# A change to a kernel

A Trainium2 kernel in Tile. Each change is traced through the code before it is run; then its result is given, and at the end why.

## The inputs

From the reference program:

~~~python
D_MODEL = 1024
BATCH = 1
SEQ = 256
DEPTH = 2
GRID_W = 64
CTX_LEN = 256
N_FOURIER_GROUPS = 4
FOURIER_GROUP = 128
FOURIER_WIDTH = N_FOURIER_GROUPS * FOURIER_GROUP
N_Q_HEADS = 8
N_KV_HEADS = 2
HEAD_DIM = 64
GROUP = N_Q_HEADS // N_KV_HEADS
ATTN_WIDTH = N_Q_HEADS * HEAD_DIM
KV_WIDTH = N_KV_HEADS * HEAD_DIM
WINDOW = 128
BLOCK = 128
ROPE_BASE = 10000.0
OFF_Q = FOURIER_WIDTH
OFF_K = OFF_Q + ATTN_WIDTH
OFF_V = OFF_K + KV_WIDTH
OFF_G = OFF_V + KV_WIDTH
IN_WIDTH = OFF_G + 2 * D_MODEL
D_FF_DENSE = 2816
N_EXPERTS = 8
TOP_K = 2
D_FF_EXPERT = 3584
N_DENSE = (DEPTH + 1) // 2
N_MOE = DEPTH // 2
N_MOD = 6
EPS = 1e-6
NEG = -1e30
kernel_name = "hybrid_fourier_swa_moe_dit"
_drawn_inputs = setup_inputs
def setup_inputs(seed: int = 0) -> dict:
    key = jax.random.key(seed)
    ks = jax.random.split(key, 21)
    f32 = jnp.float32
    nrm = lambda k, shp, s: jax.random.normal(k, shp, f32) * s
    D = D_MODEL
    return {
        "x": nrm(ks[0], (BATCH, SEQ, D), 1.0),
        "c": nrm(ks[1], (BATCH, D), 1.0),
        "ctx": nrm(ks[2], (BATCH, CTX_LEN, D), 1.0),
        "c_ctx": nrm(ks[3], (D,), 1.0),
        "w_mod": nrm(ks[4], (DEPTH, D, N_MOD * D), 0.5 * D ** -0.5),
        "b_mod": nrm(ks[5], (DEPTH, N_MOD * D), 0.02),
        "norm1_g": 1.0 + nrm(ks[6], (DEPTH, D), 0.02),
        "norm2_g": 1.0 + nrm(ks[7], (DEPTH, D), 0.02),
        "w_in": nrm(ks[8], (DEPTH, D, IN_WIDTH), D ** -0.5),
        "sink": nrm(ks[9], (DEPTH, N_Q_HEADS), 0.5),
        "w_fourier": nrm(ks[10], (DEPTH, FOURIER_WIDTH, D), FOURIER_WIDTH ** -0.5),
        "w_attn": nrm(ks[11], (DEPTH, ATTN_WIDTH, D), ATTN_WIDTH ** -0.5),
        "w_out": nrm(ks[12], (DEPTH, D, D), D ** -0.5),
        "w_gate_d": nrm(ks[13], (N_DENSE, D, D_FF_DENSE), D ** -0.5),
        "w_up_d": nrm(ks[14], (N_DENSE, D, D_FF_DENSE), D ** -0.5),
        "w_down_d": nrm(ks[15], (N_DENSE, D_FF_DENSE, D), D_FF_DENSE ** -0.5),
        "w_router": nrm(ks[16], (N_MOE, D, N_EXPERTS), D ** -0.5),
        "w_gate_e": nrm(ks[17], (N_MOE, N_EXPERTS, D, D_FF_EXPERT), D ** -0.5),
        "w_up_e": nrm(ks[18], (N_MOE, N_EXPERTS, D, D_FF_EXPERT), D ** -0.5),
        "w_down_e": nrm(ks[19], (N_MOE, N_EXPERTS, D_FF_EXPERT, D), D_FF_EXPERT ** -0.5),
        "final_g": 1.0 + nrm(ks[20], (D,), 0.02),
    }
def setup_inputs(seed=0):
    import zlib
    import numpy as np
    out = dict(_drawn_inputs(seed))
    spreads = {}
    factors = {'ctx': 2.942, 'norm1_g': 5.73, 'norm2_g': 4.626, 'sink': 8.0, 'final_g': 2.944}
    for name, (base, spread) in spreads.items():
        noise = np.random.default_rng([zlib.crc32(name.encode()), seed]).standard_normal(out[name].shape)
        drawn = base * np.exp(spread * noise) if base else spread * noise
        out[name] = __import__('jax').numpy.asarray(drawn.astype(out[name].dtype))
    for name, factor in factors.items():
        out[name] = (out[name] * factor).astype(out[name].dtype)
    return out
~~~

## The kernel

This version passes the check below. Parts that the changes do not touch are left out, as marked.

~~~python
import itertools
from contextlib import ExitStack
import numpy as np
import concourse.bass as bass
import concourse.tile as tile
from concourse import mybir
from concourse._compat import with_exitstack
from concourse.masks import make_identity
F32 = mybir.dt.float32
F32R = mybir.dt.float32r
I32 = mybir.dt.int32
AF = mybir.ActivationFunctionType
OP = mybir.AluOpType
AX = mybir.AxisListType
PSUM = bass.MemoryType.PSUM
D = 1024
KC = D // 128
# ... lines 18 to 58 left out
N_HLB = 5
NT_ = 3
NTAB = 2 * 256 + 256 + 1024
def ap_of(t, off, pat):
    return bass.AP(tensor=t.tensor, offset=t.offset + off, ap=pat)
@with_exitstack
def hybrid_kernel(ctx, tc, x, c, ctx_in, c_ctx, w_mod, b_mod, norm1_g, norm2_g, w_in, sink, w_fourier,
                  w_attn, w_out, w_gate_d, w_up_d, w_down_d, w_router, w_gate_e, w_up_e, w_down_e,
                  final_g, tabs, out, dbg=None):
    nc = tc.nc
    V, A, P_, G, S = nc.vector, nc.scalar, nc.tensor, nc.gpsimd, nc.sync
    dbg = dbg or {}
    def dump(name, ap):
        if name in dbg:
            S.dma_start(dbg[name], ap)
    const = ctx.enter_context(tc.tile_pool(name="const", bufs=1))
# ... lines 75 to 82 left out
    def step(q):
        while bgq[q]:
# ... lines 85 to 87 left out
            except StopIteration:
                bgq[q].pop(0)
# ... lines 90 to 101 left out
    def need(l, unit):
        while done.get((l, unit)) is None and step("mod"):
            pass
    class Stream:
        def __init__(self, units, hlp, look, raw_ahead):
# ... lines 107 to 116 left out
            for _ in range(raw_ahead):
                self.load()
        def load(self):
            if self.loaded == len(self.units):
                return
            n, parts = self.units[self.loaded]
            pool, tag = next(self.slots)
            t = pool.tile([128, 8, 256], F32, name="raw", tag=tag)
            k0 = 0
            for ap, nk in parts:
                S.dma_start(t[:, k0:k0 + nk, :], ap)
                k0 += nk
            self.raw[self.loaded] = t
            self.loaded += 1
        def split(self):
# ... lines 132 to 138 left out
            lo = self.hlp.tile([128, 8, 128], F32R, name="wl", tag="wl")
            A.activation(h[:, :n, :], src, AF.Copy)
            self.limb[i] = (h, lo)
            self.split_n += 1
            self.owed = lambda: V.tensor_tensor(lo[:, :n, :], src, h[:, :n, :].bitcast(F32), op=OP.subtract)
        def low(self):
            if self.owed is None:
# ... lines 146 to 149 left out
            if k == 1:
                del self.raw[ui]
                self.load()
# ... lines 153 to 156 left out
        def take(self):
            while self.split_n <= self.next:
                self.split()
            if self.split_n == self.next + 1:
                self.low()
            r = self.limb.pop(self.next)
            self.next += 1
            return r
    def wcols(w, off_rows, n, c0, width):
        return ap_of(w, off_rows * width + c0, [[width, 128], [128 * width, n], [1, 256]])
    def mm3(stream, ps, wh, wl, ks, acts, start=True, stop=True):
# ... lines 168 to 174 left out
        stream.ahead()
    cvec = const.tile([128, KC, 2], F32, name="cvec")
    cld = const.tile([128, 2, KC], F32, name="cld")
    S.dma_start(cld[:, 0, :], ap_of(c, 0, [[KC, 128], [1, KC]]))
    S.dma_start(cld[:, 1, :], ap_of(c_ctx, 0, [[KC, 128], [1, KC]]))
# ... lines 180 to 182 left out
    G.memset(ones, 1.0)
    one_col = const.tile([128, 15], F32, name="one_col")
    G.memset(one_col, 0.0)
    G.memset(one_col[:, 7:8], 1.0)
    mhalf = const.tile([128, 4], F32, name="mhalf")
    G.memset(mhalf, -0.5)
    A.activation(cvec.rearrange("p k v -> p v k"), cld, AF.Silu)
    xT = const.tile([128, KC, T2], F32, name="xT")
    mod = [const.tile([128, 48, 2], F32, name=f"mod{l}") for l in range(2)]
    cols = const.tile([128, 128], F32, name="cols")
    A1 = const.tile([128, KC, 2], F32, name="A1")
    A2 = const.tile([128, KC, 2], F32, name="A2")
    ga = const.tile([128, KC, 2], F32, name="ga")
    sink_b = const.tile([128, 16], F32, name="sink_b")
# ... lines 197 to 203 left out
    def adaln_units(ps_pool, todo, raw_at, nraw, acc_at, nacc, queue, rows=None, may=None):
        total, first, nv0 = sum(t[2] for t in todo), todo[0], todo[0][2]
        gathered = [0, None]
        def finish(l, u, nv, acc):
            if rows:
                while may and not may():
                    yield
                if gathered[1] is None:
# ... lines 212 to 218 left out
                if gathered[0] == total:
                    rw = rows()
                    A.activation(rw[:total, :], ps[:total, :], AF.Copy)
                    yield
                    nu = len(todo)
                    pt = ps_pool.tile([128, 4, nu, nv], F32, name="psm", tag="t", bufs=NT_)
                    for ct in range(4):
                        P_.transpose(pt[:, ct].rearrange("p u v -> p (u v)"),
                                     rw[:total, ct * 128:(ct + 1) * 128], ident[:total, :total])
# ... lines 228 to 236 left out
            ps = ps_pool.tile([128, 4, 2], F32, name="psm", tag="t", bufs=NT_)
# ... lines 238 to 246 left out
        def load(i):
            l, u, nv = todo[i // 8]
            r = raw_at(i)
            queue.dma_start(r, ap_of(w_mod, l * D * NMOD * D + (i % 8) * NMOD * D + u * 512,
                                 [[KC * NMOD * D, 128], [1, 512]]))
            return r
        late = []
        raws = [load(i) for i in range(nraw)]
        yield
        for i in range(8 * len(todo)):
# ... lines 257 to 259 left out
            r = raws.pop(0)
            for v in range(nv):
                s = cvec[:, kc, v:v + 1]
                if kc == 0:
                    V.tensor_scalar(acc[v], r, s, None, op0=OP.mult)
                else:
                    V.scalar_tensor_tensor(acc[v], r, s, acc[v], op0=OP.mult, op1=OP.add)
                yield
            if i + nraw < 8 * len(todo):
                raws.append(load(i + nraw))
# ... lines 270 to 277 left out
            if late and kc == 1:
                yield from finish(*late.pop(0))
        yield
        while late:
            yield from finish(*late.pop(0))
    def scale_cols(dst, l, chunk, gcol, nv):
        V.scalar_tensor_tensor(dst[:, :, :nv], mod[l][:, chunk * 8:chunk * 8 + 8, :nv], 1.0,
                               gcol[:, :, None].to_broadcast([128, 8, nv]), op0=OP.add, op1=OP.mult)
    def gate_cols(l, chunk, factor, nv):
        V.tensor_scalar(ga[:, :, :nv], mod[l][:, chunk * 8:chunk * 8 + 8, :nv], factor, None, op0=OP.mult)
    def make_rstd(src, t0, nt):
        sl = slice(t0, t0 + nt)
        V.tensor_scalar(v4[:, sl], src, 1.0 / D, EPS, op0=OP.mult, op1=OP.add)
        G.tensor_tensor(rstd[:, sl], v4[:, sl], mhalf[:, sl], op=OP.pow)
    def sum_squares(ch, ssum, q, lo, hi):
        if ch == 0:
            A.activation(ssum[:, lo:hi], xT[:, ch, lo:hi], AF.Square)
            return
        A.activation(q, xT[:, ch, lo:hi], AF.Square)
        V.tensor_tensor(ssum[:, lo:hi], ssum[:, lo:hi], q, op=OP.add)
    def stats(ssum, v, ps_pool):
        ps = ps_pool.tile([128, 2], F32, name="pst", tag="t", bufs=NT_)
# ... lines 300 to 303 left out
    class Norm:
        def __init__(self, scale, shift, ring, dg, ps_pool, limbs=None, keep=None, tb=NT_):
            self.scale, self.shift, self.ring, self.dg = scale, shift, ring, dg
            self.limbs, self.keep, self.t, self.n = limbs, keep, {}, 0
            self.psb = ps_pool.tile([128, 512], F32, name="psb", tag="t", bufs=tb)
        def begin(self, v):
            dg = self.dg[:, 2 * v:2 * v + 2, :]
            V.tensor_tensor(dg, ident[:, None, :].to_broadcast([128, 2, 128]),
                            rstd[:, 2 * v:2 * v + 2, None].to_broadcast([128, 2, 128]), op=OP.mult)
            P_.matmul(self.psb[:, v * 256:(v + 1) * 256], ones, dg.rearrange("p t i -> p (t i)"),
# ... lines 314 to 316 left out
        def a(self, ch, v):
            if ch >= KC:
# ... lines 319 to 323 left out
            if self.keep is not None:
                V.scalar_tensor_tensor(t, xT[:, ch, sl], self.scale[:, ch, v:v + 1], self.psb[:, sl],
                                       op0=OP.mult, op1=OP.mult)
                return
            V.tensor_tensor(t, xT[:, ch, sl], self.psb[:, sl], op=OP.mult)
            G.tensor_scalar(t2, t, self.scale[:, ch, v:v + 1], self.shift[:, ch, v:v + 1],
                            op0=OP.mult, op1=OP.add)
        def chunk(self, ch, v):
            self.a(ch + 2, v)
            sl = slice(v * 256, (v + 1) * 256)
            t, t2 = self.t.pop((ch, v))
            if self.keep is not None:
                A.activation(self.keep[:, ch, :], t, AF.Identity, bias=self.shift[:, ch, v:v + 1])
                return
            hh, hl = self.limbs
# ... lines 339 to 341 left out
    def two(n, nk, acts):
        w = [stream.take(), stream.take()]
        ps = [psA.tile([128, 512], F32, name="psp", tag="mm", bufs=3) for _ in range(2)]
        for k in range(nk):
# ... lines 346 to 351 left out
            if k == nk // 2:
                stream.low()
        stream.ahead()
        return ps
    def tail(nk, acts, done_with, hooks):
        w = [stream.take() for _ in range(3)]
        ps = [psA.tile([128, 512], F32, name="psp", tag="mm", bufs=3) for _ in range(3)]
        n = 0
        for v in range(2):
            sl = slice(v * 256, (v + 1) * 256)
            for i, (wh, wl) in enumerate(w):
                for k in range(nk):
# ... lines 364 to 367 left out
                    for f in hooks.get((v, i, k), ()):
# ... lines 369 to 373 left out
    def pair(stream, psA, hh, hl, norm=None, hooks={}):
        w = [stream.take(), stream.take()]
        ps = [psA.tile([128, 512], F32, name="psp", tag="mm", bufs=3) for _ in range(2)]
        for v in range(2) if norm else (None,):
            sl = slice(v * 256, (v + 1) * 256) if norm else slice(0, T2)
            for k in range(KC):
                if norm:
                    norm.chunk(k, v)
                for f in hooks.get((v, k), ()):
                    f()
                if k >= 6 and v != 0 and stream.split_n < len(stream.halves):
                    stream.split()
# ... lines 386 to 388 left out
                for p, (wh, wl) in zip(ps, w):
                    P_.matmul(p[:, sl], wh[:, k, :], hl[:, k, sl], start=False, stop=(k == KC - 1))
        stream.low()
        return ps
    def attention(l, nt, sb, ps_pool, QS, QS_at, KK, VV, o_out, prog):
# ... lines 394 to 397 left out
        def ready(i):
            return i >= len(items) or QS_at.get(2 * items[i][0] + items[i][2], 1 << 30) <= ticks[0]
        def scores(i):
# ... lines 401 to 416 left out
            snk = sink_b[:, l * 8 + h:l * 8 + h + 1]
            V.tensor_scalar(st[:, 1:2], st[:, 0:1], snk, -1.0, op0=OP.max, op1=OP.mult)
# ... lines 419 to 428 left out
        def divide(i):
# ... lines 430 to 434 left out
            V.tensor_scalar(p[:, :n], p[:, :n], st[:, 5:6], None, op0=OP.mult)
        def flip(i):
# ... lines 437 to 441 left out
            hi, lo = PT[j, t]
            pt = ps_pool.tile([128, 4, 128], F32, name="ptr", tag="t", bufs=NT_)
            p = Pt.pop(i)[0]
            for k in range(nk):
                P_.transpose(pt[:, k, :], p[:, k * 128:(k + 1) * 128], ident)
            A.activation(hi[:, :nk, a, :], pt[:, :nk, :], AF.Copy)
            rest.append(lambda: V.tensor_tensor(lo[:, :nk, a, :], pt[:, :nk, :], hi[:, :nk, a, :].bitcast(F32),
                                                op=OP.subtract))
        def values(j, t):
            k0, k1 = keys(t)
            nk = (k1 - k0) // 128
            hi, lo = PT.pop((j, t))
            po = ps_pool.tile([128, 256], F32, name="po", tag="t", bufs=NT_)
            for k in range(nk):
                for src in (hi, lo):
                    P_.matmul(po, VV[:, k0 // 128 + k, j // 2, :], src[:, k, :, :].rearrange("p a q -> p (a q)"),
                              start=(k == 0 and src is hi), stop=(k == nk - 1 and src is lo))
# ... lines 459 to 461 left out
            A.activation(half, po[64:128, :], AF.Copy)
# ... lines 463 to 466 left out
            if t == nt - 1:
                r = o32.pop(j)[:, :nt * 128]
                A.activation(o_out[:, 0, j, :], r, AF.Copy)
# ... lines 470 to 478 left out
        for i, (j, t, a) in enumerate(items):
# ... lines 480 to 483 left out
            if rest:
                rest.pop()()
# ... lines 486 to 492 left out
        rest.pop()()
# ... lines 494 to 497 left out
    def fourier_first(streams, sb, ps_pool, u, nab):
        r = []
        for s in range(streams):
            ps = ps_pool.tile([128, 2, 256], F32, name="psab", tag="mm", bufs=3)
            for k in range(2):
                t0 = s * 256 + k * 128
                P_.matmul(ps[:, k, :], u[:, t0:t0 + 128], four_c, start=True, stop=True)
            ab = sb.tile([128, 2, 256], F32, name="ab", tag="ab", bufs=nab)
            A.activation(ab, ps, AF.Copy)
# ... lines 507 to 509 left out
    def fourier_second(abs_, g, ps_pool, f_out):
        for s, ab in enumerate(abs_):
# ... lines 512 to 517 left out
            A.activation(f_out[:, 0, g, sl], ps, AF.Copy)
            V.tensor_tensor(f_out[:, 1, g, sl], ps, f_out[:, 0, g, sl].bitcast(F32), op=OP.subtract)
    def mixer_units(l):
        base = l * D * IN_W
        def win(c0):
            return (8, [(ap_of(w_in, base + c0, [[IN_W, 128], [128 * IN_W, 8], [1, 256]]), 8)])
        def sq(w, rows, c0):
            return ap_of(w, l * rows * D + c0, [[D, 128], [128 * D, rows // 128], [1, 256]])
# ... lines 526 to 535 left out
    def dense_units():
        us = []
        for a, b in PARTS:
            for j in range(a, b, 2):
                for w in (w_gate_d, w_up_d):
                    us.append((8, [(ap_of(w, j * 128, [[FF_D, 128], [128 * FF_D, 8], [1, 256]]), 8)]))
            for f2 in range(4):
                us.append((b - a, [(ap_of(w_down_d, a * 128 * D + f2 * 256,
                                          [[D, 128], [128 * D, b - a], [1, 256]]), b - a)]))
        return us
    tabp = A_st.enter_context(tc.tile_pool(name="tabp", bufs=1))
    four_c = tabp.tile([128, 256], F32, name="four_c")
    masks = tabp.tile([128, 2, 128], F32R, name="masks")
    ident_r = tabp.tile([128, 128], F32R, name="ident_r")
    tab = []
    def load_tab():
        tab.clear()
        for i, o_ in enumerate((0, 768, 1280)):
            tab.append(tabp.tile([128, 512], F32, name=f"tab{i}", tag="tab", bufs=3))
            S.dma_start(tab[i], ap_of(tabs, o_, [[NTAB, 128], [1, 512]]))
    rope = lambda i: tab[0][:, i * 256:(i + 1) * 256]
    four_t = lambda a, k: tab[1 + a][:, k * 256:(k + 1) * 256]
    hlp = A_st.enter_context(tc.tile_pool(name="hl", bufs=4))
    rA = A_st.enter_context(tc.tile_pool(name="rA", bufs=2))
    hh0 = rA.tile([128, KC, T2], F32R, name="hh", tag="r16")
    hl0 = rA.tile([128, KC, T2], F32R, name="hl", tag="r16")
    psA = A_st.enter_context(tc.tile_pool(name="psA", bufs=2, space=PSUM))
    with ExitStack() as st:
        ld = st.enter_context(tc.tile_pool(name="ld", bufs=1))
        rows = ld.tile([128, 128], F32, name="rows")
        mraw, part, hx, xin, early, early_w = {}, {}, {}, {}, [], []
        big = lambda nm: ld.tile([128, 2048], F32, name=nm, tag="big", bufs=4)
        def mload(c):
            mraw[c] = big("mraw").rearrange("p (k n) -> p k n", k=8)
            for i in range(2):
                S.dma_start(mraw[c][:, :, i * 128:(i + 1) * 128],
                            ap_of(w_mod, i * D + c * 128, [[KC * NMOD * D, 128], [NMOD * D, 8], [1, 128]]))
        def xload(s):
            src = (x, ctx_in)[s]
            xin[s] = big("xin").rearrange("p (t n) -> p t n", t=2)
            S.dma_start(xin[s], ap_of(src, 0, [[D, 128], [128 * D, 2], [1, D]]))
        tx = ld.tile([128, KC, T2], F32, name="tx")
        c4 = ld.tile([128, KC, 4], F32R, name="c4")
        A.activation(c4[:, :, 0:2], cvec, AF.Copy)
        V.tensor_tensor(c4[:, :, 2:4], cvec, c4[:, :, 0:2].bitcast(F32), op=OP.subtract)
        both = ld.tile([4, 2], F32, name="both")
        V.tensor_tensor(both, ident[0:4, 0:2], ident[0:4, 2:4], op=OP.add)
# ... lines 583 to 601 stand in the diff
            to_mod(c, pc)
        def on_dve(c, k0=0, k1=8):
            if k0 == 0:
                part[c] = [ld.tile([128, 256], F32, name="acc", tag=f"acc{v}", bufs=1) for v in range(2)]
            for kc in range(k0, k1):
                for v in range(2):
                    sc, acc = cvec[:, kc, v:v + 1], part[c][v]
                    if kc == 0:
                        V.tensor_scalar(acc, mraw[c][:, kc, :], sc, None, op0=OP.mult)
                    else:
                        V.scalar_tensor_tensor(acc, mraw[c][:, kc, :], sc, acc, op0=OP.mult, op1=OP.add)
        def dve_cols(c):
            pc = psA.tile([128, 2, 2], F32, name="psm", tag="t", bufs=NT_)
            for i in range(2):
                for v in range(2):
                    P_.matmul(pc[:, i, v:v + 1], part[c][v][:, i * 128:(i + 1) * 128], ones[:, 0:1],
                              start=True, stop=True)
            to_mod(c, pc)
        def to_mod(c, pc):
            for i in range(2):
                j = i * 8 + c
                V.tensor_tensor(mod[0][:, j, :], pc[:, i, :], bcol(0)[:, j:j + 1].to_broadcast([128, 2]), op=OP.add)
            V.scalar_tensor_tensor(A1[:, c, :], mod[0][:, 8 + c, :], 1.0, g1col(0)[:, c:c + 1].to_broadcast([128, 2]),
                                   op0=OP.add, op1=OP.mult)
        def x_in(s):
            for t in range(2):
                junk = tx[:, 2 * t:2 * t + 2, :].rearrange("p a b -> p (a b)")
                A.activation(junk, xin[s][:, t, :], AF.Square, accum_out=ss4[:, 2 * s + t:2 * s + t + 1])
                for q in range(2):
                    pt = psA.tile([128, 4, 128], F32, name="pt", tag="s", bufs=2)
                    for k in range(4):
                        P_.transpose(pt[:, k, :], xin[s][:, t, (4 * q + k) * 128:(4 * q + k + 1) * 128], ident)
                    t0 = s * 256 + t * 128
                    dst = xT[:, 4 * q:4 * q + 4, t0:t0 + 128]
                    if q == 0 or s == 0:
                        V.tensor_copy(dst, pt)
                    else:
                        A.activation(dst, pt, AF.Copy)
            make_rstd(ss4[:, 2 * s:2 * s + 2], 2 * s, 2)
        def over_tokens(v):
            if v == 0:
                hx["psb"] = psA.tile([128, 512], F32, name="psb", tag="mm", bufs=3)
            dg = ld.tile([128, 2, 128], F32, name="dg", tag="dg", bufs=2)
            V.tensor_tensor(dg, ident[:, None, :].to_broadcast([128, 2, 128]),
                            rstd[:, 2 * v:2 * v + 2, None].to_broadcast([128, 2, 128]), op=OP.mult)
            P_.matmul(hx["psb"][:, v * 256:(v + 1) * 256], ones, dg.rearrange("p t i -> p (t i)"),
# ... lines 648 to 660 stand in the diff
                vs = slice(v * 256, (v + 1) * 256)
                eng.tensor_scalar(t2[:, vs], tx[:, c, vs], A1[:, c, v:v + 1], mod[0][:, c, v:v + 1],
                                  op0=OP.mult, op1=OP.add)
                A.activation(hh0[:, c, vs], tx[:, c, vs], AF.Identity, bias=mod[0][:, c, v:v + 1],
                             scale=A1[:, c, v:v + 1])
            V.tensor_tensor(hl0[:, c, :], t2, hh0[:, c, :].bitcast(F32), op=OP.subtract)
        def take():
            early_w.append(stream.take())
            early.append(psA.tile([128, 512], F32, name="psp", tag="mm", bufs=3) if len(early) < 3 else
                         psA.tile([128, 512], F32, name="psq", tag="s", bufs=2))
        def prods(tiles, chunks):
            for i in tiles:
                wh, wl = early_w[i]
                for k in chunks:
                    P_.matmul(early[i], wh[:, k, :], hh0[:, k, :], start=(k == 0), stop=False)
                    P_.matmul(early[i], wl[:, k, :], hh0[:, k, :], start=False, stop=False)
                    P_.matmul(early[i], wh[:, k, :], hl0[:, k, :], start=False, stop=(k == KC - 1))
        def small():
            S.dma_start(rows[0:96, :], ap_of(b_mod, 0, [[128, 96], [1, 128]]))
            S.dma_start(rows[96:112, :], ap_of(norm1_g, 0, [[128, 16], [1, 128]]))
            S.dma_start(rows[112:128, :], ap_of(norm2_g, 0, [[128, 16], [1, 128]]))
        def gain_cols():
            pr = psA.tile([128, 128], F32, name="pr", tag="t", bufs=NT_)
            P_.transpose(pr, rows, ident)
            V.tensor_copy(cols, pr)
        def make_masks():
            V.tensor_copy(ident_r, ident)
            mk = ld.tile([128, 2, 128], F32, name="mk")
            G.memset(mk, 0.0)
            G.affine_select(out=mk[:, 0, :], in_=mk[:, 0, :], pattern=[[-1, 128]], base=0,
                            channel_multiplier=1, compare_op=OP.is_ge, fill=NEG)
            G.affine_select(out=mk[:, 1, :], in_=mk[:, 1, :], pattern=[[1, 128]], base=0,
                            channel_multiplier=-1, compare_op=OP.is_ge, fill=NEG)
            V.tensor_copy(masks, mk)
        stream = Stream(mixer_units(0) + dense_units() + mixer_units(1), hlp, 3, 0)
        xload(0)
# ... lines 697 to 757 stand in the diff
        n = T2 if l == 0 else TL
        hh, hl = limbs
        attn_st = ExitStack()
        def proj(nn):
            wh, wl = stream.take()
            ps = psA.tile([128, 512], F32, name="psp", tag="mm", bufs=3)
            mm3(stream, ps[:, :nn], wh, wl, range(8), [(hh[:, k, :nn], hl[:, k, :nn]) for k in range(8)])
            return ps
        pre = list(pre)
        lp = mixer_st[l].enter_context(tc.tile_pool(name=f"lp{l}", bufs=1))
        at = attn_st.enter_context(tc.tile_pool(name=f"attn{l}", bufs=1))
        KK = [[at.tile([128, T2], F32R, name=f"kk{kv}{i}") for i in range(2)] for kv in range(NKV)]
        VV = at.tile([128, 4, NKV, 128], F32R, name="VV")
        QS = {}
        def rotate(dst, ps, nn, scale):
            raw = at.tile([128, 256], F32, name="rraw", tag="rr", bufs=2)
            sh = at.tile([128, 256], F32, name="rsh", tag="rr", bufs=2)
            A.activation(raw, ps[:, :256], AF.Copy, scale=scale)
            if nn > 256:
                A.activation(dst[:, 256:nn], ps[:, 256:nn], AF.Copy, scale=scale)
            V.stream_shuffle(sh, raw, [(j + 16) % 32 for j in range(32)])
            V.tensor_tensor(raw, raw, rope(0), op=OP.mult)
            V.tensor_tensor(sh, sh, rope(1), op=OP.mult)
            V.tensor_tensor(dst[:, :256], raw, sh, op=OP.add)
        def q_tile(j):
            ps = pre.pop(0) if pre else proj(n)
            q = lp.tile([128, 512], F32, name="q", tag=f"q{j % 2}", bufs=1)
            rotate(q, ps, n, 0.125)
            pending.append(lambda: q_limbs(j, q))
        def q_limbs(j, q):
            for a in range(2):
                QS_at[2 * j + a] = ticks[0] + LAG[l]
                s_ = QS[2 * j + a] = at.tile([128, n], F32R, name="qs", tag="qs", bufs=4)
                me, ot = slice(a * 64, a * 64 + 64), slice(64 - a * 64, 128 - a * 64)
                A.activation(s_[me, :], q[me, :n], AF.Copy)
                V.tensor_tensor(s_[ot, :], q[me, :n], s_[me, :].bitcast(F32), op=OP.subtract)
        def settle():
            while pending:
                pending.pop(0)()
# ... lines 797 to 800 left out
        A.activation(vt, psv, AF.Copy)
        for kv in range(NKV):
            hi, lo = KK[kv]
            src = slice(kv * 64, kv * 64 + 64)
            for d in (src, slice(64 - kv * 64, 128 - kv * 64)):
                A.activation(hi[d, :], kt[src, :], AF.Copy)
                V.tensor_tensor(lo[d, :], kt[src, :], hi[src, :].bitcast(F32), op=OP.subtract)
        pace.update(PACE[l])
        q_tile(0)
        pv = psA.tile([128, 4, NKV, 64], F32, name="pv", tag="t", bufs=NT_)
# ... lines 811 to 813 left out
        A.activation(VV[:, :, :, 0:64], pv, AF.Copy)
# ... lines 815 to 818 left out
        bgq["attn"].append(attention(l, n // 128, at, psA, QS, QS_at, KK, VV, o, prog))
        q_tile(1)
        U, AB = {}, {}
        def u_tile(g):
            ps = proj(n)
            U[g] = lp.tile([128, 512], F32, name="U", tag="U", bufs=2)
            A.activation(U[g][:, :n], ps[:, :n], AF.Copy)
            settle()
        def first(g):
            AB[g] = fourier_first(n // 256, lp, psA, U.pop(g), 2)
        def second(g):
            fourier_second(AB.pop(g), g, psA, ft)
# ... lines 831 to 848 left out
        def gate(pool, tag, bufs, width=512):
# ... lines 850 to 853 left out
        def halves(src):
            for k in range(2):
                wh, wl = stream.take()
                for i in range(2):
                    ps = psA.tile([128, 512], F32, name="psp", tag="mm", bufs=3)
                    mm3(stream, ps[:, :n], wh, wl, range(i * 4, i * 4 + 4),
# ... lines 860 to 862 left out
        for p in range(2):
            for i, ps in halves(ft):
# ... lines 865 to 868 left out
                A.activation(yf[f][:, :n], ps[:, :n], AF.Copy)
# ... lines 870 to 875 left out
            for i in range(4):
                f = 4 * p + i
                t = gate(lp, "q0", 1)
                V.scalar_tensor_tensor(yf[f][:, :n], t[:, :n], 1.0, yf[f][:, :n], op0=OP.add, op1=OP.mult)
# ... lines 880 to 888 left out
        yh = mg.tile([128, KC, n], F32R, name="yh")
        yl = mg.tile([128, KC, n], F32R, name="yl")
        for p in range(2):
            th = [gate(mg, "th", 4, n) for _ in range(4)]
            for i, ps in halves(o):
                f = 4 * p + i
                y = mg.tile([128, n], F32, name="y1", tag="y1", bufs=1)
                V.scalar_tensor_tensor(y, th[i][:, :n], 1.0, ps[:, :n], op0=OP.add, op1=OP.mult)
                V.tensor_tensor(y, y, yf[f][:, :n], op=OP.add)
                A.activation(yh[:, f, :], y, AF.Copy)
# ... lines 899 to 903 left out
    def residual(f, ps, v):
        sl = slice(v * 256, (v + 1) * 256)
        V.scalar_tensor_tensor(xT[:, f, sl], ps[:, sl], ga[:, f, v:v + 1], xT[:, f, sl], op0=OP.mult, op1=OP.add)
    def products(n, nk, acts, ssum, q, first_f, last_f, square=True, after=None):
# ... lines 908 to 919 left out
        for f in range(f, last_f):
            wh, wl = stream.take()
            ps = psA.tile([128, 512], F32, name="psp", tag="mm", bufs=3)
            mm3(stream, ps[:, :n], wh, wl, range(nk), [acts(k) for k in range(nk)])
            done_with(f, ps)
    def tail_and_pair(nk, acts, ssum, q, scale, shift, ring, dg, hh, hl):
        norm = Norm(scale, shift, ring, dg, psA, limbs=(hh, hl))
# ... lines 927 to 929 left out
        tail(nk, acts, done_with, {(0, 2, 0): [stream.split],
                                   (1, 0, nk - 2): [lambda: stats(ssum, 0, psA)],
                                   (1, 1, 1): [stream.split],
                                   (1, 1, nk - 1): [lambda: norm.begin(0)]})
        return pair(stream, psA, hh, hl, norm, {(0, 3): [lambda: stats(ssum, 1, psA)],
                                                (0, 6): [lambda: norm.begin(1)]})
    with ExitStack() as st:
# ... lines 937 to 939 left out
        bgq["mod"].append(adaln_units(psA, [(0, u, 2) for u in (4, 5)], lambda i: mx_[2 + i % 2], 2,
                                      lambda i: mx_[:2], 1, G))
        def more_mod():
            ring = r16.tile([128, 8, T2], F32, name="ring", tag="ro")
            bgq["mod"].append(adaln_units(psA, [(0, u, 2) for u in range(6, 10)], lambda i: ring[:, i % 8, :], 8,
                                          lambda i: (mx_[:2], mx_[2:])[i % 2], 2, S,
                                          lambda: rw_of[0].tile([8, 512], F32, name="rw", tag="rw"),
# ... lines 947 to 956 left out
        hh = rA.tile([128, KC, T2], F32R, name="hh2", tag="r16")
        hl = rA.tile([128, KC, T2], F32R, name="hl2", tag="r16")
# ... lines 959 to 963 left out
        load_tab()
        dump("x1", xT)
        modp2 = st.enter_context(tc.tile_pool(name="modp2", bufs=1, side="right"))
        pace["mod"] = 0.5
        for todo in ([(0, u, 2) for u in range(10, 12)], [(1, u, 2) for u in range(4)],
                     [(1, u, 1) for u in range(4, 12)]):
            bgq["mod"].append(adaln_units(
                psA, todo, lambda i: modp2.tile([128, 512], F32, name="rawm", tag="rawm", bufs=8), 8,
                lambda i: [modp2.tile([128, 512], F32, name="acc", tag="acc", bufs=4) for _ in range(2)], 2, S,
                lambda: modp2.tile([8, 512], F32, name="rw", tag="rw")))
# ... lines 974 to 976 left out
        for a, b in PARTS:
            ah = r16.tile([128, 8, T2], F32R, name="ah", tag="ro")
            al = r16.tile([128, 8, T2], F32R, name="al", tag="ro")
            for j in range(a, b, 2):
                sg = []
                for br in range(2):
                    for k in range(2):
                        if j == 0 and br == 0:
                            ps = first[k]
                        else:
                            wh, wl = stream.take()
                            ps = psA.tile([128, 512], F32, name="psp", tag="mm", bufs=3)
                            mm3(stream, ps, wh, wl, range(8), [(hh[:, i, :], hl[:, i, :]) for i in range(8)])
# ... lines 990 to 993 left out
                        else:
                            i = j - a + k
                            t = ff.tile([128, 512], F32, name="af", tag="af", bufs=2)
                            V.tensor_tensor(t, sg[k], ps, op=OP.mult)
                            A.activation(ah[:, i, :], t, AF.Copy)
# ... lines 999 to 1007 left out
        hh = rA.tile([128, KC, T2], F32R, name="hh", tag="r16")
        hl = rA.tile([128, KC, T2], F32R, name="hl", tag="r16")
# ... lines 1010 to 1012 left out
        dump("x2", xT)
    rawx = ctx.enter_context(tc.tile_pool(name="rawx", bufs=2, side="right"))
    stream.slots = itertools.cycle([(rawx, "rawx")] * 2 + [(rawp, "raw")] * 2)
    stream.load()
    stream.load()
    def load_unit(pool_tag, ap):
        t = pool_tag[0].tile([128, 2048], F32, name="raw", tag=pool_tag[1])
        S.dma_start(t.rearrange("p (k n) -> p k n", k=ap.shape[1]), ap)
        return t
    wr = const.tile([128, KC, NE], F32, name="wr")
    S.dma_start(wr, ap_of(w_router, 0, [[NE, 128], [128 * NE, KC], [1, NE]]))
    slot = rawx.tile([128, 2, 128], F32, name="slot", bufs=1)
    G.iota(slot.rearrange("p a b -> p (a b)"), pattern=[[1, 256]], base=0, channel_multiplier=0,
           allow_small_or_imprecise_dtypes=True)
    before = rawx.tile([128, NE, NE], F32, name="before", bufs=1)
    G.affine_select(out=before, in_=ones[:, 0:64].rearrange("p (a b) -> p a b", a=NE),
                    pattern=[[1, NE], [-1, NE]], base=0, channel_multiplier=0, compare_op=OP.is_gt, fill=0.0)
    rt1 = lambda shape, nm: rawx.tile(shape, F32, name=nm, bufs=1)
    w_scaled, w_shift = rt1([128, KC, NE], "w_scaled"), rt1([128, KC, NE], "w_shift")
# ... lines 1032 to 1034 left out
    xl = xT[:, :, 256:512].rearrange("p c (t i) -> p c t i", t=2)
    upto = rawx.tile([128, 128], F32, name="upto", bufs=1)
    G.affine_select(out=upto, in_=ones, pattern=[[1, 128]], base=0, channel_multiplier=-1,
                    compare_op=OP.is_gt, fill=0.0)
    def one_hot(d, e, base):
        for t in range(2):
            V.tensor_scalar(d[:, t, :], slot[:, base // 128, :], pos[:, t, e:e + 1], sel[:, t, e:e + 1],
                            op0=OP.is_equal, op1=OP.mult)
    with ExitStack() as st:
        r16 = st.enter_context(tc.tile_pool(name="r8", bufs=2))
        srow, hrow = [], []
        def rows_of_norm(mg):
            scale_cols(A2, 1, 4, g2col(1), 1)
            V.tensor_tensor(w_scaled, wr, A2[:, :, 0:1].to_broadcast([128, KC, NE]), op=OP.mult)
            V.tensor_tensor(w_shift, wr, mod[1][:, 24:32, 0:1].to_broadcast([128, KC, NE]), op=OP.mult)
# ... lines 1050 to 1055 left out
            pb = psA.tile([128, NE], F32, name="pb", tag="t", bufs=NT_)
# ... lines 1057 to 1059 left out
            for rows, col in ((srow, A2[:, :, 0:1]), (hrow, mod[1][:, 24:32, 0:1])):
                for q in range(2):
                    dg = mg.tile([128, 4, 128], F32, name="dg", tag="dg")
                    V.tensor_tensor(dg, ident[:, None, :].to_broadcast([128, 4, 128]),
                                    col[:, 4 * q:4 * q + 4].to_broadcast([128, 4, 128]), op=OP.mult)
                    for _ in range(4):
                        yield
                    p = psA.tile([128, 4, 128], F32, name="prow", tag="t", bufs=NT_)
                    P_.matmul(p, ones, dg, start=True, stop=True)
                    A.activation(rows[q], p, AF.Copy)
# ... lines 1070 to 1076 left out
        first_raw = [load_unit((raw2, "raw2"), ap_of(w_gate_e, 0, [[FF_E, 128], [128 * FF_E, 4], [1, 512]]))]
# ... lines 1078 to 1085 left out
        pl = [psA.tile([128, NE], F32, name="pl", tag="s", bufs=2) for _ in range(2)]
        px = {}
        def logits(f):
            for t in range(2):
                P_.matmul(pl[t], xT[:, f, t * 128:(t + 1) * 128], w_scaled[:, f, :],
                          start=(f == 0), stop=(f == KC - 1))
        def by_tokens(f):
            for t in range(2):
                if f % 4 == 0:
                    px[t] = psA.tile([128, 4, 128], F32, name="px", tag="t", bufs=NT_)
                P_.transpose(px[t][:, f % 4, :], xT[:, f, t * 128:(t + 1) * 128], ident)
        def scaled(q, t):
            V.tensor_tensor(xa[t][q], px[t], srow[q], op=OP.mult)
            A.activation(xl[:, 4 * q:4 * q + 4, t, :], px[t], AF.Copy)
# ... lines 1100 to 1114 left out
        stats(ssum, 0, psA)
        scaled(1, 1)
        for t in range(2):
            V.scalar_tensor_tensor(lg[:, t, :], pl[t], rstd[:, t:t + 1], lgb, op0=OP.mult, op1=OP.add)
        me = lg[:, :, :, None].to_broadcast([128, 2, NE, NE])
        ot = lg[:, :, None, :].to_broadcast([128, 2, NE, NE])
        V.tensor_tensor(cmp, ot, me, op=OP.is_gt)
        V.tensor_tensor(eq, ot, me, op=OP.is_equal)
        V.tensor_tensor(eq, eq, before[:, None].to_broadcast([128, 2, NE, NE]), op=OP.mult)
        V.tensor_tensor(cmp, cmp, eq, op=OP.add)
        V.tensor_reduce(rank, cmp, AX.X, OP.add)
        V.tensor_scalar(sel, rank, 1.5, None, op0=OP.is_lt)
        pp = psA.tile([128, 3, NE], F32, name="pp", tag="t", bufs=NT_)
# ... lines 1128 to 1132 left out
        def normed(t):
            for q in range(2):
                x_ = xa[t][q].rearrange("p k i -> p (k i)")
                V.scalar_tensor_tensor(x_, x_, rstd[:, t:t + 1], hrow[q].rearrange("p k i -> p (k i)"),
                                       op0=OP.mult, op1=OP.add)
                A.activation(th[:, t, q * 512:(q + 1) * 512], x_, AF.Copy)
        normed(0)
        normed(1)
# ... lines 1141 to 1151 left out
        dump("x3", xT)
    A_st.close()
    with ExitStack() as st:
        raw3 = st.enter_context(tc.tile_pool(name="raw3", bufs=N_RAW3, side="right"))
        hlB = st.enter_context(tc.tile_pool(name="hlB", bufs=N_HLB))
# ... lines 1157 to 1159 left out
        ga2b = xT[:, :, 0:128]
        fgb = xT[:, :, 128:256]
        def expert_units():
            us = []
            blocks = [(e, b) for e in range(NE) for b in range(NB)]
            for j in range(len(blocks) + 1):
                if j < len(blocks):
                    e, b = blocks[j]
                    for w in (w_gate_e, w_up_e):
                        for q in range(2):
                            us.append(ap_of(w, (e * D + q * 512) * FF_E + b * 512,
                                            [[FF_E, 128], [128 * FF_E, 4], [1, 512]]))
                if j > 0:
                    e, b = blocks[j - 1]
                    for q in range(2):
                        us.append(ap_of(w_down_e, (e * FF_E + b * 512 + q * 256) * D,
# ... lines 1176 to 1178 left out
        class Flow:
            def __init__(self, first=()):
# ... lines 1181 to 1185 left out
                while self.n_load < len(slots_of):
                    self.load()
            def load(self):
                i = self.n_load
                if i < len(self.us):
                    self.raw[i] = load_unit(slots_of[i % len(slots_of)], self.us[i])
                    self.n_load += 1
            def split(self):
                i = self.n_split
                if i < 2 * len(self.us):
                    r = self.raw[i // 2][:, (i % 2) * 1024:(i % 2) * 1024 + 1024]
                    h = hlB.tile([128, 1024], F32R, name="eh", tag="eh")
                    lo = hlB.tile([128, 1024], F32R, name="el", tag="el")
                    A.activation(h, r, AF.Copy)
                    V.tensor_tensor(lo, r, h.bitcast(F32), op=OP.subtract)
                    self.limb[i] = (h, lo)
                    self.n_split += 1
                    if i % 2:
                        del self.raw[i // 2]
                        self.load()
            def take(self, look=N_HLB - 2):
                while self.n_split <= min(self.next + look, 2 * len(self.us) - 1):
                    self.split()
                r = self.limb.pop(self.next)
                self.next += 1
                return r
# ... lines 1212 to 1214 left out
        def weights():
# ... lines 1216 to 1219 left out
            V.tensor_tensor(comb, comb, sel, op=OP.mult)
            V.tensor_reduce(mx, comb, AX.X, OP.add)
            V.reciprocal(mx, mx)
            V.tensor_tensor(comb, comb, mx[:, :, None].to_broadcast([128, 2, NE]), op=OP.mult)
        def rows_of_gates():
            dg = []
            for q in range(2):
                dg.append(ex.tile([128, 4, 128], F32, name="dgx", tag="ych", bufs=2))
                V.tensor_tensor(dg[q], ident[:, None, :].to_broadcast([128, 4, 128]),
                                ga[:, 4 * q:4 * q + 4, 0:1].to_broadcast([128, 4, 128]), op=OP.mult)
            yield
            for q in range(2):
                p = psB.tile([128, 4, 128], F32, name="pgb", tag="t")
                P_.matmul(p, ones, dg[q], start=True, stop=True)
                A.activation(ga2b[:, 4 * q:4 * q + 4, :], p, AF.Copy)
                yield
            S.dma_start(fgb, ap_of(final_g, 0, [[0, 128], [128, KC], [1, 128]]))
        late_weights = [weights]
        def gather(e, base, store):
# ... lines 1239 to 1243 left out
            xs = [ex.tile([128, KC, 128], F32R, name=nm, tag=nm) for nm in ("xh", "xlo")]
            store.update(x=xs)
            for q in range(2):
                for src, xe in zip((th, tl), xs):
# ... lines 1248 to 1253 left out
                    if src is th:
                        A.activation(xe[:, 4 * q:4 * q + 4, :], p, AF.Copy)
# ... lines 1256 to 1258 left out
            if late_weights:
                late_weights.pop()()
# ... lines 1261 to 1272 left out
        def scatter(py, info, last):
            for q in range(2):
# ... lines 1275 to 1278 left out
                V.scalar_tensor_tensor(yt, py[q].rearrange("p (k i) -> p k i", k=4), info["cs"],
                                       ga2b[:, s4, :], op0=OP.mult, op1=OP.mult)
                A.activation(yh, yt, AF.Copy)
# ... lines 1282 to 1292 left out
        def experts(base, flow):
# ... lines 1294 to 1302 left out
            for j in range(len(blocks) + 1):
                if j < len(blocks):
# ... lines 1305 to 1310 left out
                    for br, ps in enumerate((pg, pu)):
                        for q in range(4):
                            wh, wl = flow.take()
# ... lines 1314 to 1321 left out
                        if br == 0:
                            sg = ex.tile([128, 512], F32, name="sg", tag="sg")
                            A.activation(sg, pg, AF.Silu)
                            if j > 0:
                                transpose_act(act.pop(j - 1), aT, j - 1)
                    a = ex.tile([128, 512], F32, name="a", tag="a")
                    V.tensor_tensor(a, sg, pu, op=OP.mult)
                    act[j] = a
                else:
                    transpose_act(act.pop(j - 1), aT, j - 1)
                if j > 0:
                    e, b = blocks[j - 1]
                    ah, al = aT.pop(j - 1)
# ... lines 1335 to 1392 left out
~~~

## The check

Each version is built for the chip and then run in the instruction-level simulator with its race detector on. The run must end, and the outputs must be finite and agree with the reference within bounds. A version can fail by a data race, a semaphore race, a deadlock, NaN or inf, wrong values, a read of memory that it has not written, or a refusal by the build. The simulator fills memory that was never written with NaN and refuses most reads of bytes that still belong to an earlier tile. Tile gives a tile its slot at its first write; tiles of one tag take their slots in the order in which the code first writes them, while other ready work may be reordered; a deadlock over slots is found when the kernel is built.

## Change 1, to the kernel above

~~~diff
--- before.py
+++ after.py
@@ -583,19 +583,20 @@
         def limbs(c, eng):
             part[c] = []
             for i in range(2):
-                h = ld.tile([128, 4, 256], F32R, name="mh", tag="mh", bufs=3)
-                lo = ld.tile([128, 4, 256], F32R, name="ml", tag="ml", bufs=3)
+                h = ld.tile([128, 4, 256], F32R, name="mh", tag="mh", bufs=4)
+                lo = ld.tile([128, 4, 256], F32R, name="ml", tag="ml", bufs=4)
                 src = mraw[c][:, 4 * i:4 * i + 4, :]
                 A.activation(h, src, AF.Copy)
                 eng.tensor_tensor(lo, src, h.bitcast(F32), op=OP.subtract)
                 part[c].append((h, lo))
         def on_pe(c):
-            ps = psA.tile([4, 256], F32, name="psg", tag="t", bufs=NT_)
+            ps = hx["g", c] = psA.tile([4, 256], F32, name="psg", tag="t", bufs=NT_)
             for kc in range(8):
                 for z, w in enumerate(part[c][kc // 4]):
                     P_.matmul(ps, c4[:, kc, :], w[:, kc % 4, :], start=(kc == 0 and z == 0), stop=(kc == 7 and z == 1))
+        def columns(c):
             rw = ld.tile([4, 256], F32, name="rw", tag="rw", bufs=2)
-            A.activation(rw, ps, AF.Copy)
+            A.activation(rw, hx.pop(("g", c)), AF.Copy)
             pc = psA.tile([128, 2, 2], F32, name="psm", tag="t", bufs=NT_)
             for i in range(2):
                 P_.matmul(pc[:, i, :], rw[:, i * 128:(i + 1) * 128], both, start=True, stop=True)
@@ -648,13 +649,10 @@
                       start=True, stop=True)
         def scaled_x(c0, c1, eng):
             for c in range(c0, c1):
-                if eng is G:
-                    if "sbb" not in hx:
-                        hx["sbb"] = ld.tile([128, 512], F32, name="sbb", tag="sbb", bufs=1)
-                        A.activation(hx["sbb"], hx["psb"], AF.Copy)
-                    eng.tensor_tensor(tx[:, c, :], xT[:, c, :], hx["sbb"], op=OP.mult)
-                else:
-                    eng.tensor_tensor(tx[:, c, :], xT[:, c, :], hx["psb"], op=OP.mult)
+                if eng is G and "sbb" not in hx:
+                    hx["sbb"] = ld.tile([128, 512], F32, name="sbb", tag="sbb", bufs=1)
+                    A.activation(hx["sbb"], hx["psb"], AF.Copy)
+                eng.tensor_tensor(tx[:, c, :], xT[:, c, :], hx.get("sbb", hx["psb"]), op=OP.mult)
         def normed(c, eng):
             t2 = ld.tile([128, 512], F32, name="t2", tag="t2", bufs=2)
             for v in range(2):
@@ -697,61 +695,52 @@
         small()
         xload(1)
         mload(0)
+        mload(1)
         stream.load()
         x_in(0)
         gain_cols()
         over_tokens(0)
         x_in(1)
-        mload(1)
+        mload(2)
+        mload(3)
         over_tokens(1)
         limbs(0, V)
-        scaled_x(0, 2, V)
-        mload(2)
+        scaled_x(0, 1, V)
         on_pe(0)
-        stream.load()
-        scaled_x(2, 8, G)
+        limbs(1, V)
+        columns(0)
+        scaled_x(1, 4, G)
         take()
         take()
         normed(0, V)
-        mload(3)
-        limbs(1, V)
-        on_pe(1)
-        prods((0, 1), (0,))
-        normed(1, G)
-        mload(4)
-        on_dve(2)
-        prods((0, 1), (1,))
-        mload(5)
-        take()
-        take()
-        dve_cols(2)
-        normed(2, G)
-        limbs(3, V)
-        on_pe(3)
-        prods((0, 1), (2,))
-        normed(3, G)
-        prods((2, 3), (0, 1, 2))
-        on_dve(4)
-        mload(6)
-        prods((0, 1, 2, 3), (3,))
-        mload(7)
-        load_tab()
-        S.dma_start(four_c, ap_of(tabs, 512, [[NTAB, 128], [1, 256]]))
-        S.dma_start(sink_b, ap_of(sink, 0, [[0, 128], [1, 16]]))
-        dve_cols(4)
-        normed(4, G)
-        limbs(5, V)
-        on_pe(5)
-        normed(5, G)
-        prods((0, 1, 2, 3), (4,))
-        limbs(6, V)
-        on_pe(6)
-        normed(6, G)
-        prods((0, 1, 2, 3), (5,))
-        limbs(7, V)
-        on_pe(7)
-        normed(7, V)
-        prods((0, 1, 2, 3), (6, 7))
+        for c in range(1, KC + 2):
+            if c == 2:
+                stream.load()
+            if c + 3 < KC:
+                mload(c + 3)
+            if c == 4:
+                load_tab()
+                S.dma_start(four_c, ap_of(tabs, 512, [[NTAB, 128], [1, 256]]))
+                S.dma_start(sink_b, ap_of(sink, 0, [[0, 128], [1, 16]]))
+            if c + 1 < KC:
+                limbs(c + 1, V)
+            if c < KC:
+                on_pe(c)
+            if c > 1 and c - 2 < KC:
+                prods((0, 1), (c - 2,))
+            if c == 4:
+                take()
+                take()
+                prods((2, 3), (0, 1))
+            if c < KC:
+                columns(c)
+                normed(c, V)
+            if c > 3 and c < 7:
+                scaled_x(c, c + 1, G)
+            if c >= 4 and c - 2 < KC:
+                prods((2, 3), (c - 2,))
+            if c == 6:
+                scaled_x(7, 8, V)
         make_masks()
     dump("xT", xT)
     def mixer(l, limbs, r16, psk, psv, when_mixed=None, when_merging=None, pre=()):
~~~

### Trace

**Step 1. Hunks in order.**
- `limbs`: tags "mh" and "ml" go from 3 to 4 slots of [128, 4, 256] F32R, 4 KiB per partition each.
- `on_pe` is cut in two. Its PSUM tile "psg" (tag "t") is kept in `hx["g", c]`, and the new `columns(c)` pops it, copies it to "rw" and makes "psm" (tag "t").
- `scaled_x`: once `"sbb"` exists, every engine reads it; otherwise `psb` is read.
- Schedule: the straight list becomes a loop over `range(1, KC + 2)`, that is 1 to 9. All chunks now go through `limbs`/`on_pe`, and `on_dve` and `dve_cols` are no longer called. The orders of `mload`, `stream.load`, `take`, `prods`, `normed` and `scaled_x` change.

**Step 2. Can the "big" ring (4 slots) jam?** First writes run xin0, xin1, mraw0, mraw1, which fill slots 0 to 3. `mload(2)` comes after `x_in(0)` and takes slot 0. `mload(3)` follows `x_in(1)` and takes slot 1. At c=1 `mload(4)` needs mraw0, whose readers in `limbs(0, V)` are already written. At c=2 `mload(5)` needs mraw1, read by `limbs(1, V)` before the loop. At c=3 `mload(6)` needs mraw2, read by `limbs(2)` at c=1. At c=4 `mload(7)` needs mraw3, read by `limbs(3)` at c=2. Every release precedes its reuse in code order, so there is no cycle.

**Step 3. "mh"/"ml" with 4 slots.** Each `limbs` takes two of each. `limbs(0)` has slots 0 and 1; `on_pe(0)` reads them before the loop. `limbs(1)` has 2 and 3. At c=1 `limbs(2)` reuses 0 and 1, then `on_pe(1)` reads 2 and 3. At c=6 `limbs(7)` reuses those of `limbs(5)`, read by `on_pe(5)` at c=5. At c=7 the condition `c + 1 < KC` is false. Two chunks live at once need exactly four slots. The growth is 8 KiB, less the unused "acc0" and "acc1" of 1 KiB each; the full space total cannot be formed from the printed lines.

**Step 4. PSUM tags.** Tag "t" has 3 slots: pr, then psg(0), psm(0), psg(1), psm(1) and so on. Each psg is popped in the same trip, by `hx.pop(("g", c))`, the key that `hx["g", c]` set. At most psg and psm are live together.

Tag "mm" has 3 slots: psb, then two psp from the first `take()` pair. At c=4 the third psp needs psb's slot. The readers of psb are `scaled_x(0, 1, V)` and the copy `A.activation(hx["sbb"], hx["psb"], AF.Copy)` in `scaled_x(1, 4, G)`. Later calls get "sbb"; the default argument `hx["psb"]` is only evaluated as a handle. So psb is free by then. The fourth accumulator, psq, uses tag "s", whose pt tiles are finished after `x_in(1)`.

**Step 5. Is any product left out or misplaced?** Tiles 0 and 1 get chunk c-2 at c=2 to 9, hence 0 to 7, with start at k=0 and stop at k=7. Tiles 2 and 3 get 0 and 1 at c=4, then 2 in the same trip, 3 at c=5, up to 7 at c=9. All four groups are complete and each has its own bank. `normed(c-2)` always precedes them in code.

**Step 6. The weight stream.** Only one `stream.load()` precedes the first two takes. They consume halves 0 and 1 of unit 0; after half 1, `if k == 1:` deletes the raw tile and calls `self.load()`, bringing unit 1. The load at c=2 brings unit 2. The takes at c=4 need unit 1, which is present. The inner lines of `split` are partly left out, but nothing printed contradicts this.

**Step 7. Engines and operands.** `scaled_x(…, G)` reads xT and sbb, both SBUF, so GpSimd touches no PSUM. `scaled_x(7, 8, V)` also reads sbb. `columns` reads PSUM on ScalarE, which is allowed. `normed(c, V)` has SBUF operands only. Two SBUF inputs of a Vector instruction start at partition 0 here, so the quadrant hazard of the Trainium skill's VectorE page does not arise.

**Step 8. Who writes `tx[:, c, :]` before `normed(c, V)` reads it?** `normed` reads it twice: `eng.tensor_scalar(t2[:, vs], tx[:, c, vs], ...)` and `A.activation(hh0[:, c, vs], tx[:, c, vs], ...)`.
- c=0: `scaled_x(0, 1, V)` is written earlier.
- c=1, 2, 3: `scaled_x(1, 4, G)` is before the loop.
- c=4: the trip runs `columns(c)`, `normed(c, V)`, and only then `if c > 3 and c < 7: scaled_x(c, c + 1, G)`. The read of `tx[:, 4, :]` stands before its only product write.
- c=5 and c=6: the same order, read first.
- c=7: `scaled_x(7, 8, V)` ran at c=6, so this one is in order.

**Step 9. Could something else have filled chunk 4?** The other writer of tx is the `junk` output in `x_in`: `tx[:, 2 * t:2 * t + 2, :]` with t in 0, 1. That covers chunks 0 to 3 only. `tx` is allocated once with no tag sharing visible, and `ld` has bufs=1. No printed line writes `tx[:, 4, :]` before `normed(4, V)`.

Can reordering rescue it? Dependencies are taken from the traced order: the later `scaled_x(4, 5, G)` is a write after the read, so it is held until `normed(4)` has finished reading. The two `normed` readers therefore see unwritten bytes on every schedule. The tile as a whole has been written, so its slot exists and no slot wait forms a cycle.

**Step 10. What follows downstream.** Had the read been let through, the NaN fill would pass into `t2`, `hh0[:, 4, :]`, `hl0` and then all four accumulators through `prods`. The same holds for chunks 5 and 6.

**Step 11. Weighing.** Rings, banks and the product groups close. The read of `tx[:, 4, :]` at trip c=4 precedes its writer and is certain. It is met as a read of memory never written, ahead of any NaN in an output, which would be the other face of the same fault. The forecast is a failure by an uninitialised read, with NaN as the second choice.

Verdict before the run: it reads memory that it has not written, or goes out of bounds (chance of passing: 3 in 100).

### Result

The version read memory that it had not written, or went out of bounds.

~~~text
RuntimeError: Attempt to read data for sbuf tensor tx_113 (id: 30) accessed memory that's uninitialized
~~~

## Trying a fix

Steps 8 and 9 of the trace found this fault. The tensor `tx_113` (id 30) in the message is the tile `tx`. The message gives no chunk; in code order the first bad read is in `normed(4, V)`, and chunks 5 and 6 share the slip.

~~~diff
--- before.py
+++ after.py
@@ -736,6 +736,6 @@
                 columns(c)
                 normed(c, V)
-            if c > 3 and c < 7:
-                scaled_x(c, c + 1, G)
+            if c > 2 and c < 6:
+                scaled_x(c + 1, c + 2, G)
             if c >= 4 and c - 2 < KC:
                 prods((2, 3), (c - 2,))
~~~

Trips 3, 4 and 5 now write chunks 4, 5 and 6 on GpSimd, each one trip before its `normed`; trip 6 still writes chunk 7. All eight chunks are written once. No tile, slot or bank is added, and `sbb` exists before the loop. The remaining risk is a second fault that the early stop hid, such as a race or a wrong value; the traced rings and product groups make that unlikely. Chance of passing: 92 in 100.

The patched version passed the check.

The run confirms that the read error is gone and that no fault hidden behind it fails the check; the patched version was not run on a chip. The patch cures the fault and gives up no part of the change: the products stay in the loop on GpSimd, one trip earlier. The old call placed ahead of `normed(c, V)` would serve too. "All eight chunks are written once" holds for the products alone: `junk` also writes chunks 0 to 3.

## Why change 1 failed

The deciding rule is the check's: bytes that a VectorE or ScalarE instruction takes as float input must be written before they are read. Dependencies follow the traced order, so a later write waits for the read and cannot help. Before the change, `scaled_x(0, 2, V)` and `scaled_x(2, 8, G)` stood ahead of every `normed`.

A chip would be harmed too (not run): by the code, those chunks of `hh0` and `hl0` would be built from whatever bytes lay in `tx`, and they feed the four accumulators.

The trace in hindsight. The forecast was right. Step 8 decided it, and step 9 closed the escape by counting the `junk` ranges. Recounted, the "big" ring order, four slots for two chunks of "mh" and "ml", the reuse of the slot of psb, and products 0 to 7 for all four tiles agree with the code. Step 6 rested partly on left-out lines of `split`, as it said. One sentence of step 9 is false as worded: "The tile as a whole has been written". At `normed(4, V)` only chunks 0 to 3 of `tx` had been written; that is enough for the slot to exist, which is all that the step drew from it. The result settles the doubt of step 9 about another writer of `tx`. The patched version, which keeps the rings, PSUM tags and stream loads, supports steps 2 to 6 in the simulator.

To carry over. When straight-line calls are folded into a loop, take each chunk index in turn and check that its producer comes before its first reader in code order, whether before the loop, in an earlier trip or earlier in the same trip, counting scratch writes to the same tile only for the chunks they really cover.
